# A change to a kernel

A Trainium2 kernel in raw Bass for eight cores. Each change is traced through the code before it is run; then its result is given, and at the end why.

## The inputs

From the reference program:

~~~python
D_MODEL = 2048
BATCH = 4
SEQ = 2048
DEPTH = 1
CHUNK = 64
Q_BLOCK = 128
SB_HEADS = 8
SB_HEAD_DIM = 128
SB_WIDTH = SB_HEADS * SB_HEAD_DIM
MLA_HEADS = 8
MLA_NOPE_DIM = 128
MLA_ROPE_DIM = 64
MLA_V_DIM = 128
MLA_Q_RANK = 512
MLA_KV_RANK = 256
MLA_QK_DIM = MLA_NOPE_DIM + MLA_ROPE_DIM
MLA_WIDTH = MLA_HEADS * MLA_V_DIM
MIX_WIDTH = SB_WIDTH + MLA_WIDTH
IN_COLS = 3 * SB_WIDTH + MLA_Q_RANK + MLA_KV_RANK + MLA_ROPE_DIM
D_FF = 5632
CONV_WIDTH = 3
ROPE_THETA = 10000.0
EPS = 1e-6
def setup_inputs(seed: int = 0) -> dict:
    key = jax.random.key(seed)
    ks = jax.random.split(key, 20)
    f32 = jnp.float32
    L = DEPTH
    def wt(k, shape, fan_in):
        return jax.random.normal(k, shape, f32) * fan_in ** -0.5
    def gain(k, shape):
        return 1.0 + 0.02 * jax.random.normal(k, shape, f32)
    x = jax.random.normal(ks[0], (BATCH, SEQ, D_MODEL), f32)
    positions = jnp.tile(jnp.arange(SEQ, dtype=jnp.int32)[None, :], (BATCH, 1))
    return {
        "x": x,
        "positions": positions,
        "g_attn_pre": gain(ks[1], (L, D_MODEL)),
        "w_in": wt(ks[2], (L, D_MODEL, IN_COLS), D_MODEL),
        "g_cq": gain(ks[3], (L, MLA_Q_RANK)),
        "w_uq": wt(ks[4], (L, MLA_Q_RANK, MLA_HEADS * MLA_QK_DIM), MLA_Q_RANK),
        "g_ckv": gain(ks[5], (L, MLA_KV_RANK)),
        "w_ukv": wt(ks[6], (L, MLA_KV_RANK, MLA_HEADS * (MLA_NOPE_DIM + MLA_V_DIM)), MLA_KV_RANK),
        "g_out_sb": gain(ks[7], (L, SB_WIDTH)),
        "g_out_mla": gain(ks[8], (L, MLA_WIDTH)),
        "w_o": wt(ks[9], (L, MIX_WIDTH, D_MODEL), MIX_WIDTH),
        "g_attn_post": gain(ks[10], (L, D_MODEL)),
        "g_ffn_pre": gain(ks[11], (L, D_MODEL)),
        "w_up": wt(ks[12], (L, D_MODEL, 2 * D_FF), D_MODEL),
        "conv_w": wt(ks[13], (L, CONV_WIDTH, 2 * D_FF), CONV_WIDTH),
        "conv_b": 0.02 * jax.random.normal(ks[14], (L, 2 * D_FF), f32),
        "w_down": wt(ks[15], (L, D_FF, D_MODEL), D_FF),
        "g_ffn_post": gain(ks[16], (L, D_MODEL)),
    }
~~~

## The kernel

This version passes the check below. Parts that the changes do not touch are left out, as marked.

~~~python
import math
import numpy as np
import ml_dtypes
import concourse.bass as bass
import concourse.mybir as mybir
from concourse.bass_utils import run_bass_kernel_spmd
F32 = mybir.dt.float32
BF16 = mybir.dt.bfloat16
I32 = mybir.dt.int32
AF = mybir.ActivationFunctionType
ALU = mybir.AluOpType
AX = mybir.AxisListType
PI = math.pi
D = 2048
S = 2048
NB = 4
CH = 258
CHP = 264
DFF = 5632
NCT = 44
EPS = 1e-6
NEG = -30000.0
CHUNKS = ([0, 2, 5, 7], [1, 3, 4, 6])
NKB = [4, 8, 12, 16]
GCQ, GCKV, GOSB, GOMLA, GPRE, CB, CW0, CW1, CW2, INVF, PHS, NG = 0, 4, 6, 14, 22, 38, 126, 214, 302, 390, 391, 392
IDB, ONES, NTRI, NCOM = 0, 1, 2, 3
SC_SB = 128 ** -0.5
SC_ML = 192 ** -0.5
NMS = 10
NMM = 14
class Arena:
    def __init__(self, nc, lo, hi):
        self.nc = nc
        self.free = [(lo, hi)]
        self.live = {}
        self.uid = 0
    def alloc(self, name, shape, dtype, top=False):
        bpe = 4 if dtype in (F32, I32) else 2
        n = 1
        for d in shape[1:]:
            n *= d
        size = (n * bpe + 31) // 32 * 32
        order = range(len(self.free) - 1, -1, -1) if top else range(len(self.free))
        for i in order:
            a, b = self.free[i]
            if b - a >= size:
                if top:
                    self.free[i] = (a, b - size)
                    a = b - size
                else:
                    self.free[i] = (a + size, b)
                self.uid += 1
                h = self.nc.alloc_sbuf_tensor_at(f"{name}_{self.uid}", list(shape), dtype, offset=a)
                self.live[name] = (a, size)
                return h
        raise RuntimeError(f"arena OOM for {name} size {size}; free={self.free}")
    def release(self, *names):
        for name in names:
            a, size = self.live.pop(name)
            self.free.append((a, a + size))
        self.free.sort()
        merged = []
        for a, b in self.free:
            if merged and merged[-1][1] == a:
                merged[-1] = (merged[-1][0], b)
            else:
                merged.append((a, b))
        self.free = [(a, b) for a, b in merged if b > a]
def msb_idx(s, kb):
    off = kb - (NKB[s] - 5)
    return None if off < 0 else 5 * (s // 2) + off
def mml_idx(s, kb):
    if s == 0:
        return kb
    off = kb - (NKB[s] - 5)
    return None if off < 0 else 4 + 5 * (s // 2) + off
def build_program():
    nc = bass.Bass("TRN2", target_bir_lowering=False)
    pe, act, dve, pool, sp = nc.tensor, nc.scalar, nc.vector, nc.gpsimd, nc.sync
    def din(name, shape, dtype=F32):
        return nc.dram_tensor(name, list(shape), dtype, kind="ExternalInput")
    x_p = din("x_p", [32, 128, 4, 256])
    x_own = din("x_own", [1024, D])
    x_halo = din("x_halo", [8, D])
    pos_ctx = din("pos_ctx", [1, S], I32)
    wk_d = din("wk_p", [8, 128, 16, 128])
    wv_d = din("wv_p", [4, 128, 16, 256])
    wq_d = din("wq_p", [8, 128, 16, 128])
    wckv_d = din("wckv_p", [128, 16, 256])
    wcq_d = din("wcq_p", [128, 16, 512])
    wkr_d = din("wkr_p", [128, 16, 128])
    wuq_d = din("wuq_p", [8, 128, 4, 256])
    wuk_d = din("wuk_p", [8, 128, 2, 128])
    wuv_d = din("wuv_p", [2, 128, 2, 512])
    w_o = din("w_o", [D, D])
    wup_d = din("wup_p", [NCT, 2, 128, 16, 128])
    wdn_d = din("wdn_p", [4, 11, 128, 4, 512])
    gp_d = din("gp", [128, NG])
    grow = din("grow", [3, D])
    cbf_d = din("cbf", [128, 4, 128], BF16)
    psum_d = din("pairsum", [128, 128])
    msb_d = din("msb", [128, NMS, CHP], BF16)
    mml_d = din("mml", [128, NMM, CHP], BF16)
    hf_d = din("hflag", [128, 8])
    sel_d = din("sel", [128, 8])
    out_d = nc.dram_tensor("out", [1024, D], F32, kind="ExternalOutput")
    x1s_d = nc.dram_tensor("x1s", [1024, D], F32)
    w_o_v = w_o.ap().rearrange("(k p) c -> p k c", p=128)
    def sem(name):
        return nc.alloc_semaphore(name)
    A = nc.alloc_sbuf_tensor
    cbf = A("cbf_s", [128, 4, 128], BF16)
    gp = A("gp_s", [128, NG], F32)
    pairsum = A("pairsum_s", [128, 128], F32)
    eps_t = A("eps_t", [128, 1], F32)
    ssA = A("ssA", [128, 52], F32)
    rsA = A("rsA", [128, 52], F32)
    ssF = A("ssF", [128, 32], F32)
    rsF = A("rsF", [128, 8], F32)
    hf = A("hf_s", [128, 8], F32)
    sel = A("sel_s", [128, 8], F32)
    ssq = A("ssq", [128, 2, 9], F32)
    rso = A("rso", [128, 2, 9], F32)
    psA = nc.alloc_psum_tensor("psA", [128, 4, 512], F32)
    psB = nc.alloc_psum_tensor("psB", [128, 4, 512], F32)
    def PST(i):
        return psA if i < 4 else psB
    def PS(i, lo, hi, p0=0, p1=128):
        return PST(i)[p0:p1, i % 4, lo:hi]
    def PSB(i):
        return PST(i)[:, i % 4, :].bitcast(BF16)
    def PSV(i, dims, off=0):
        return bass.AP(PST(i), (i % 4) * 512 + off, [[2048, 128]] + dims)
    mm = pe.matmul
    s_bar = sem("phase_barrier")
    passed = [0]
    def barrier():
        passed[0] += 1
        for e in (pe, act, dve, pool, sp):
            e.drain().then_inc(s_bar, 1)
            e.wait_ge(s_bar, 5 * passed[0])
    s_hf = sem("hflag_loaded")
    s_gp, s_cbf, s_const, s_cset = sem("gp_loaded"), sem("cbf_loaded"), sem("const_loaded"), sem("const_set")
    AR = Arena(nc, (nc.sbuf_base + 31) // 32 * 32, nc.sbuf_top)
    xT = AR.alloc("xT", [128, 16, S], BF16)
    xO = AR.alloc("xO", [128, 16, 4, CHP], BF16)
    ckvnT = AR.alloc("ckvnT", [128, 2, S], BF16)
    krT = AR.alloc("krT", [128, S], BF16)
    CSo = AR.alloc("CSo", [128, 4, CH], F32)
    wk = AR.alloc("wk", [128, 16, 128], BF16)
    wv = AR.alloc("wv", [128, 16, 256], BF16)
    kT = [AR.alloc("kT0", [128, S], BF16)]
    vv = [AR.alloc("vv0", [128, 16, 256], BF16)]
    wkr = AR.alloc("wkr", [128, 16, 128], BF16)
    wckv = AR.alloc("wckv", [128, 16, 256], BF16)
    NXA = 7
    xa = [AR.alloc(f"xa{i}", [128, 4, 256], F32) for i in range(NXA)]
    sq = [AR.alloc(f"sq{i}", [128, 4, 256], BF16) for i in range(3)]
    rsb = [AR.alloc(f"rsb{i}", [128, 256], F32) for i in range(2)]
    tmpi = AR.alloc("tmpi", [128, 512], I32)
    tang = AR.alloc("tang", [128, 512], F32)
    tflg = AR.alloc("tflg", [128, 512], F32)
    CS = [AR.alloc(f"CS{i}", [128, 512], F32) for i in range(2)]
    krt = AR.alloc("krt", [128, 512], F32)
    sqk = AR.alloc("sqk", [128, 4, CHP], BF16)
    rbk = AR.alloc("rbk", [128, 512], F32)
    s_pos, s_tab, s_sin = sem("pos_loaded"), sem("table_step"), sem("table_sin")
    s_xa = [sem(f"xa_loaded{i}") for i in range(NXA)]
    s_wkr, s_wckv, s_wk, s_wv, s_wq, s_wcq = (sem("wkr_loaded"), sem("wckv_loaded"), sem("wk_loaded"),
                                              sem("wv_loaded"), sem("wq_loaded"), sem("wcq_loaded"))
    s_sq, s_one, s_ln, s_rs, s_nrm = (sem("x_squared"), sem("x_summed"), sem("x_ln"), sem("x_rsqrt"), sem("x_normed"))
    s_ck, s_cks, s_ckl, s_ckll, s_ckr, s_ckn = (sem("ckv_matmul"), sem("ckv_squared"), sem("ckv_summed"), sem("ckv_ln"),
                                                sem("ckv_rsqrt"), sem("ckv_normed"))
    s_kr, s_krt, s_krs, s_krd = sem("kr_matmul"), sem("kr_rotated"), sem("kr_summed"), sem("kr_done")
    s_lo, s_sel, s_cso = sem("own_lower"), sem("own_selected"), sem("own_table")
    s_f0, s_f0e = sem("first_head_matmul"), sem("first_head_evac")
    s_cq, s_cqs, s_cql, s_cqll, s_cqr, s_cqn = (sem("cq_matmul"), sem("cq_squared"), sem("cq_summed"), sem("cq_ln"),
                                                sem("cq_rsqrt"), sem("cq_normed"))
    sp.dma_start(out=gp[:], in_=gp_d.ap()).then_inc(s_gp, 16)
    sp.dma_start(out=tmpi[:], in_=bass.AP(pos_ctx, 0, [[0, 128], [1, 512]])).then_inc(s_pos, 16)
    sp.dma_start(out=cbf[:], in_=cbf_d.ap()).then_inc(s_cbf, 16)
    pool.memset(eps_t[:], EPS).then_inc(s_cset, 1)
    pool.memset(ssA[:], 0.0).then_inc(s_cset, 1)
    pool.memset(rsA[:], 0.0).then_inc(s_cset, 1)
    pool.memset(ssq[:], 0.0).then_inc(s_cset, 1)
    F0 = []
    for n in range(4):
        F0 += [("K", n), ("V", 2 * n), ("V", 2 * n + 1)]
    F0 += [("Q", s) for s in range(4)]
    AR.release(*[f"xa{i}" for i in range(NXA)], "sq0", "sq1", "sq2")
    wcq = AR.alloc("wcq", [128, 16, 512], BF16)
    wq = AR.alloc("wq", [128, 16, 128], BF16)
    qT = [AR.alloc("qT0", [128, 4, CHP], BF16)]
    msk = AR.alloc("msk", [128, NMS, CHP], BF16)
    AR.release("wkr", "wckv")
    cqnT = AR.alloc("cqnT", [128, 4, 4, CHP], BF16)
    s_msk = sem("msb_loaded")
    def a_sp():
        def load(p):
            if p >= NXA:
                sp.wait_ge(s_nrm, p - NXA + 1)
            sp.dma_start(out=xa[p % NXA][:], in_=x_p.ap()[p]).then_inc(s_xa[p % NXA], 16)
        for p in range(4):
            load(p)
        sp.dma_start(out=sel[:], in_=sel_d.ap()).then_inc(s_const, 16)
        sp.dma_start(out=pairsum[:], in_=psum_d.ap()).then_inc(s_const, 16)
        sp.wait_ge(s_tab, 2)
        sp.dma_start(out=tmpi[:], in_=bass.AP(pos_ctx, 512, [[0, 128], [1, 512]])).then_inc(s_pos, 16)
        for p in range(4, 32):
            load(p)
            if p in (15, 23):
                n = p // 8 + 1
                sp.wait_ge(s_tab, 2 * n)
                sp.dma_start(out=tmpi[:], in_=bass.AP(pos_ctx, n * 512, [[0, 128], [1, 512]])).then_inc(s_pos, 16)
        sp.dma_start(out=hf[:], in_=hf_d.ap()).then_inc(s_hf, 16)
        sp.wait_ge(s_nrm, 32)
        sp.wait_ge(s_one, 32)
        sp.dma_start(out=msk[:], in_=msb_d.ap()).then_inc(s_msk, 16)
    def a_pool():
        pool.wait_ge(s_xa[3], 16)
        pool.dma_start(out=wckv[:], in_=wckv_d.ap(), max_dma_last_dim=8192).then_inc(s_wckv, 16)
        pool.dma_start(out=wkr[:], in_=wkr_d.ap(), max_dma_last_dim=8192).then_inc(s_wkr, 16)
        pool.dma_start(out=wk[:], in_=wk_d.ap()[0], max_dma_last_dim=8192).then_inc(s_wk, 16)
        pool.dma_start(out=wv[:], in_=wv_d.ap()[0], max_dma_last_dim=8192).then_inc(s_wv, 16)
        pool.wait_ge(s_nrm, 32)
        pool.wait_ge(s_one, 32)
        pool.dma_start(out=wcq[:], in_=wcq_d.ap(), max_dma_last_dim=8192).then_inc(s_wcq, 16)
        pool.dma_start(out=wq[:], in_=wq_d.ap()[0], max_dma_last_dim=8192).then_inc(s_wq, 16)
        pool.wait_ge(s_f0, F0.index(("K", 3)) + 1)
        pool.dma_start(out=wk[:], in_=wk_d.ap()[1], max_dma_last_dim=8192).then_inc(s_wk, 16)
        pool.wait_ge(s_f0, F0.index(("V", 7)) + 1)
        pool.dma_start(out=wv[:], in_=wv_d.ap()[1], max_dma_last_dim=8192).then_inc(s_wv, 16)
        pool.wait_ge(s_f0, len(F0))
        pool.dma_start(out=wq[:], in_=wq_d.ap()[1], max_dma_last_dim=8192).then_inc(s_wq, 16)
    def f0_parts(u):
        kind, n = F0[u]
        if kind == "K":
            return kT[0][:, n * 512:(n + 1) * 512], PS(6 + u % 2, 0, 512)
        if kind == "V":
            return vv[0][:, 2 * n:2 * n + 2, :], PSV(6 + u % 2, [[256, 2], [1, 256]])
        return qT[0][:, n, 0:CH], PS(6 + u % 2, 0, CH)
    def a_pe():
        def ones(g, q):
            if g >= 8:
                return
            p = 4 * g + q
            pe.wait_ge(s_sq, p + 1)
            if q == 0 and g >= 2:
                pe.wait_ge(s_ln, g - 1)
            for k in range(4):
                r = mm(PS(g % 2, 0, 256), cbf[:, ONES, :], sq[p % 3][:, k, :], start=(q == 0 and k == 0), stop=(q == 3 and k == 3))
            r.then_inc(s_one, 1)
        def first(u):
            kind, n = F0[u]
            if u >= 2:
                pe.wait_ge(s_f0e, u - 1)
            if kind == "K":
                pe.wait_ge(s_wk, 16)
                for k in range(16):
                    r = mm(PS(6 + u % 2, 0, 512), wk[:, k, :], xT[:, k, n * 512:(n + 1) * 512], start=(k == 0), stop=(k == 15))
            elif kind == "V":
                pe.wait_ge(s_wv, 16)
                for h in range(2):
                    for k in range(16):
                        r = mm(PS(6 + u % 2, 256 * h, 256 * h + 256), xT[:, k, (2 * n + h) * 128:(2 * n + h + 1) * 128], wv[:, k, :],
                               start=(k == 0), stop=(k == 15))
            else:
                pe.wait_ge(s_wq, 16)
                pe.wait_ge(s_sel, n + 1)
                for k in range(16):
                    r = mm(PS(6 + u % 2, 0, CH), wq[:, k, :], xO[:, k, n, 0:CH], start=(k == 0), stop=(k == 15))
            r.then_inc(s_f0, 1)
        def ckv(n, j):
            pe.wait_ge(s_wckv, 16)
            pe.wait_ge(s_nrm, 8 * n + 8)
            if n > 0:
                pe.wait_ge(s_ckn, 2 * (n - 1) + j + 1)
            for k in range(16):
                r = mm(PS(2 + j, 0, 512), wckv[:, k, j * 128:(j + 1) * 128], xT[:, k, n * 512:(n + 1) * 512], start=(k == 0), stop=(k == 15))
            r.then_inc(s_ck, 1)
        pe.wait_ge(s_cbf, 16)
        for g in range(2):
            for q in range(4):
                ones(g, q)
        for n in range(4):
            g = 2 * n + 2
            ckv(n, 0)
            ones(g, 0)
            ones(g, 1)
            ckv(n, 1)
            ones(g, 2)
            ones(g, 3)
            pe.wait_ge(s_wkr, 16)
            if n > 0:
                pe.wait_ge(s_krd, n)
            for k in range(16):
                r = mm(PS(5, 0, 512), wkr[:, k, :], xT[:, k, n * 512:(n + 1) * 512], start=(k == 0), stop=(k == 15))
            r.then_inc(s_kr, 1)
            pe.wait_ge(s_cks, 2 * n + 2)
            if n > 0:
                pe.wait_ge(s_ckll, n)
            mm(PS(4, 0, 512), cbf[:, ONES, :], sqk[:, 0:2, :].rearrange("p a b -> p (a b)")[:, 0:512], start=True, stop=False)
            mm(PS(4, 0, 512), cbf[:, ONES, :], sqk[:, 2:4, :].rearrange("p a b -> p (a b)")[:, 0:512], start=False, stop=True).then_inc(s_ckl, 1)
            ones(g + 1, 0)
            first(3 * n)
            ones(g + 1, 1)
            pe.wait_ge(s_const, 32)
            pe.wait_ge(s_krt, n + 1)
            mm(PS(5, 0, 512), pairsum[:], krt[:], start=True, stop=True).then_inc(s_krs, 1)
            first(3 * n + 1)
            ones(g + 1, 2)
            ones(g + 1, 3)
            first(3 * n + 2)
        pe.wait_ge(s_wcq, 16)
        pe.wait_ge(s_ckn, 8)
        pe.wait_ge(s_rs, 8)
        for s in range(4):
            pe.wait_ge(s_sel, s + 1)
            for j in range(4):
                if s > 0:
                    pe.wait_ge(s_cqn, 4 * (s - 1) + j + 1)
                for k in range(16):
                    r = mm(PS(j, 0, CH), wcq[:, k, j * 128:(j + 1) * 128], xO[:, k, s, 0:CH], start=(k == 0), stop=(k == 15))
                r.then_inc(s_cq, 1)
            first(12 + s)
            pe.wait_ge(s_cqs, 4 * (s + 1))
            if s == 0:
                pe.wait_ge(s_ckll, 4)
            else:
                pe.wait_ge(s_cqll, s)
            for j in range(4):
                r = mm(PS(4, 0, CH), cbf[:, ONES, :], sqk[:, j, 0:CH], start=(j == 0), stop=(j == 3))
            r.then_inc(s_cql, 1)
    def a_act():
        def square(g):
            if g >= 8:
                return
            for p in range(4 * g, 4 * g + 4):
                act.wait_ge(s_xa[p % NXA], 16 * (p // NXA + 1))
                if p >= 3:
                    act.wait_ge(s_one, p - 2)
                act.activation(sq[p % 3][:], xa[p % NXA][:], AF.Square).then_inc(s_sq, 1)
        def rsqrt(g):
            if g >= 8:
                return
            act.wait_ge(s_one, 4 * g + 4)
            if g >= 2:
                act.wait_ge(s_nrm, 4 * (g - 1))
            act.activation(rsb[g % 2][:], PS(g % 2, 0, 256), AF.Ln, scale=1.0 / D, bias=eps_t[:]).then_inc(s_ln, 1)
            act.wait_ge(s_ln, g + 1)
            act.activation(rsb[g % 2][:], rsb[g % 2][:], AF.Exp, scale=-0.5).then_inc(s_rs, 1)
        def sine(n):
            if n >= 4:
                return
            act.wait_ge(s_tab, 2 * n + 2)
            if n >= 2:
                act.wait_ge(s_krt, n - 1)
                act.wait_ge(s_cso, n - 1)
            act.activation(CS[n % 2][:], tang[:], AF.Sin).then_inc(s_sin, 1)
        def lower(n):
            act.wait_ge(s_nrm, 8 * n + 8)
            act.activation(xO[:, :, n, 2:CH], xT[:, :, 512 * n:512 * n + 256], AF.Identity, scale=sel[:, 4 + n:5 + n]).then_inc(s_lo, 1)
        def first(u):
            act.wait_ge(s_f0, u + 1)
            dst, src = f0_parts(u)
            if F0[u][0] == "Q":
                act.activation(dst, src, AF.Copy, scale=SC_SB).then_inc(s_f0e, 1)
            else:
                act.activation(dst, src, AF.Copy).then_inc(s_f0e, 1)
        act.wait_ge(s_cset, 4)
        sine(0)
        square(0)
        sine(1)
        rsqrt(0)
        square(1)
        rsqrt(1)
        act.wait_ge(s_const, 32)
        for n in range(4):
            g = 2 * n + 2
            square(g)
            for j in range(2):
                act.wait_ge(s_ck, 2 * n + j + 1)
                if n > 0 and j == 0:
                    act.wait_ge(s_ckl, n)
                act.activation(sqk[:, 2 * j:2 * j + 2, :].rearrange("p a b -> p (a b)")[:, 0:512], PS(2 + j, 0, 512), AF.Square).then_inc(s_cks, 1)
            rsqrt(g)
            lower(n)
            act.wait_ge(s_ckl, n + 1)
            if n > 0:
                act.wait_ge(s_ckn, 2 * n)
            act.activation(rbk[:], PS(4, 0, 512), AF.Ln, scale=1.0 / 256, bias=eps_t[:]).then_inc(s_ckll, 1)
            act.wait_ge(s_ckll, n + 1)
            act.activation(rbk[:], rbk[:], AF.Exp, scale=-0.5).then_inc(s_ckr, 1)
            square(g + 1)
            first(3 * n)
            act.wait_ge(s_krs, n + 1)
            act.activation(krT[:, n * 512:(n + 1) * 512], PS(5, 0, 512), AF.Copy).then_inc(s_krd, 1)
            first(3 * n + 1)
            rsqrt(g + 1)
            first(3 * n + 2)
            sine(n + 2)
        for s in range(4):
            for j in range(4):
                act.wait_ge(s_cq, 4 * s + j + 1)
                if j == 0:
                    act.wait_ge(s_ckl, 4)
                    if s > 0:
                        act.wait_ge(s_cql, s)
                act.activation(sqk[:, j, 0:CH], PS(j, 0, CH), AF.Square).then_inc(s_cqs, 1)
            first(12 + s)
            act.wait_ge(s_cql, s + 1)
            act.wait_ge(s_ckn, 8)
            if s > 0:
                act.wait_ge(s_cqn, 4 * s)
            act.activation(rbk[:, 0:CH], PS(4, 0, CH), AF.Ln, scale=1.0 / 512, bias=eps_t[:]).then_inc(s_cqll, 1)
            act.wait_ge(s_cqll, s + 1)
            act.activation(rbk[:, 0:CH], rbk[:, 0:CH], AF.Exp, scale=-0.5).then_inc(s_cqr, 1)
    s_ds, s_halo = sem("table_dve"), sem("own_halo")
    tstep, hstep = [0], [0]
    def a_dve():
        def table(n):
            def done(ins):
                ins.then_inc(s_ds, 1)
                tstep[0] += 1
                dve.wait_ge(s_ds, tstep[0])
            if n >= 4:
                return
            dve.wait_ge(s_pos, 16 * (n + 1))
            if n > 0:
                dve.wait_ge(s_sin, n)
            dve.tensor_scalar(tang[:], tmpi[:], gp[:, INVF:INVF + 1], gp[:, PHS:PHS + 1], ALU.mult, ALU.add).then_inc(s_ds, 1)
            tstep[0] += 1
            dve.wait_ge(s_ds, tstep[0])
            done(dve.tensor_scalar(tflg[:], tang[:], 1.0 / (2 * PI), None, ALU.mult))
            done(dve.tensor_copy(tmpi[:], tflg[:]))
            dve.tensor_copy(tflg[:], tmpi[:]).then_inc(s_tab, 1)
            dve.wait_ge(s_tab, 2 * n + 1)
            done(dve.scalar_tensor_tensor(tang[:], tflg[:], -2 * PI, tang[:], ALU.mult, ALU.add))
            done(dve.tensor_single_scalar(tflg[:], tang[:], PI, ALU.is_gt))
            done(dve.scalar_tensor_tensor(tang[:], tflg[:], -2 * PI, tang[:], ALU.mult, ALU.add))
            done(dve.tensor_single_scalar(tflg[:], tang[:], -PI, ALU.is_lt))
            dve.scalar_tensor_tensor(tang[:], tflg[:], 2 * PI, tang[:], ALU.mult, ALU.add).then_inc(s_tab, 1)
        def norm(g):
            if g >= 8:
                return
            dve.wait_ge(s_rs, g + 1)
            for p in range(4 * g, 4 * g + 4):
                for i in range(4):
                    k = 4 * (p % 4) + i
                    r = dve.scalar_tensor_tensor(xT[:, k, g * 256:(g + 1) * 256], xa[p % NXA][:, i, :], gp[:, GPRE + k:GPRE + k + 1],
                                                 rsb[g % 2][:], ALU.mult, ALU.mult)
                r.then_inc(s_nrm, 1)
        def select(n):
            u = sel[:, n:n + 1]
            lo = sel[:, 4 + n:5 + n]
            dve.wait_ge(s_nrm, 8 * n + 8)
            if n > 0:
                dve.tensor_scalar(xO[:, :, n, 0:2], xT[:, :, 512 * n - 2:512 * n], lo, None, ALU.mult).then_inc(s_halo, 1)
                dve.tensor_scalar(CSo[:, n, 0:2], CS[(n - 1) % 2][:, 510:512], lo, None, ALU.mult).then_inc(s_halo, 1)
            else:
                dve.memset(xO[:, :, n, 0:2], 0.0).then_inc(s_halo, 1)
                dve.memset(CSo[:, n, 0:2], 0.0).then_inc(s_halo, 1)
            dve.wait_ge(s_sin, n + 1)
            dve.tensor_scalar(CSo[:, n, 2:CH], CS[n % 2][:, 0:256], lo, None, ALU.mult).then_inc(s_halo, 1)
            dve.wait_ge(s_halo, 4 * n + 3)
            dve.scalar_tensor_tensor(xO[:, :, n, 0:2], xT[:, :, 512 * n + 254:512 * n + 256], u, xO[:, :, n, 0:2], ALU.mult, ALU.add).then_inc(s_halo, 1)
            dve.scalar_tensor_tensor(CSo[:, n, 0:2], CS[n % 2][:, 254:256], u, CSo[:, n, 0:2], ALU.mult, ALU.add)
            dve.scalar_tensor_tensor(CSo[:, n, 2:CH], CS[n % 2][:, 256:512], u, CSo[:, n, 2:CH], ALU.mult, ALU.add).then_inc(s_cso, 1)
            dve.wait_ge(s_lo, n + 1)
            dve.scalar_tensor_tensor(xO[:, :, n, 2:CH], xT[:, :, 512 * n + 256:512 * n + 512], u, xO[:, :, n, 2:CH], ALU.mult, ALU.add).then_inc(s_sel, 1)
        dve.wait_ge(s_gp, 16)
        table(0)
        table(1)
        dve.wait_ge(s_const, 32)
        norm(0)
        norm(1)
        for n in range(4):
            g = 2 * n + 2
            norm(g)
            dve.wait_ge(s_kr, n + 1)
            dve.wait_ge(s_sin, n + 1)
            if n > 0:
                dve.wait_ge(s_krs, n)
            dve.tensor_tensor(krt[:], PS(5, 0, 512), CS[n % 2][:], ALU.mult).then_inc(s_krt, 1)
            for j in range(2):
                dve.wait_ge(s_ckr, n + 1)
                dve.scalar_tensor_tensor(ckvnT[:, j, n * 512:(n + 1) * 512], PS(2 + j, 0, 512), gp[:, GCKV + j:GCKV + j + 1], rbk[:],
                                         ALU.mult, ALU.mult).then_inc(s_ckn, 1)
            norm(g + 1)
            select(n)
            table(n + 2)
        for s in range(4):
            dve.wait_ge(s_cqr, s + 1)
            for j in range(4):
                dve.scalar_tensor_tensor(cqnT[:, j, s, 0:CH], PS(j, 0, CH), gp[:, GCQ + j:GCQ + j + 1], rbk[:, 0:CH],
                                         ALU.mult, ALU.mult).then_inc(s_cqn, 1)
    a_sp()
    a_pool()
    a_pe()
    a_act()
    a_dve()
    barrier()
    AR.release("wcq", "rsb0", "rsb1", "tmpi", "tang", "tflg", "CS0", "CS1", "krt", "sqk", "rbk")
    kT.append(AR.alloc("kT1", [128, S], BF16))
    vv.append(AR.alloc("vv1", [128, 16, 256], BF16))
    qT.append(AR.alloc("qT1", [128, 4, CHP], BF16))
    oT_sb = AR.alloc("oT_sb", [128, 8, 4, CH], BF16)
    sqh = AR.alloc("sqh", [128, 4, CH], BF16)
    sqhH = AR.alloc("sqhH", [128, 4, 2], BF16)
    EZ = [AR.alloc(f"EZ{i}", [128, 2, CH], F32) for i in range(2)]
    SPt = [AR.alloc(f"SP{i}", [128, 2, CH], BF16) for i in range(2)]
    EC = AR.alloc("EC", [128, 2, CH], F32)
    Am = [AR.alloc(f"Am{i}", [128, 2, CH], BF16) for i in range(2)]
    ob = AR.alloc("ob", [128, 2, CH], F32)
    chain_a = [(3, kb) for kb in range(15, -1, -1)] + [(0, kb) for kb in range(3, -1, -1)]
    chain_b = [(2, kb) for kb in range(11, -1, -1)] + [(1, kb) for kb in range(7, -1, -1)]
    NT = 160
    def pair_of(t):
        return chain_a[t % 20], chain_b[t % 20]
    def completes(t):
        return [c for c in range(2) if pair_of(t)[c][1] == 0]
    ends = [[0, 0]]
    ncp = [0]
    for t in range(NT):
        ends.append([ends[-1][c] + (c in completes(t)) for c in range(2)])
        ncp.append(ncp[-1] + (t % 20 != 19))
    units = []
    for h in range(8):
        if h < 7:
            units += [(h, "K", n) for n in range(3)]
            if h > 0:
                units += [(h, "SS", h - 1)]
            units += [(h, "K", 3)] + [(h, "Q", n) for n in range(4)]
            if h < 6:
                units += [(h, "V", n) for n in (range(4) if h % 2 == 0 else range(4, 8))]
        else:
            units += [(h, "SS", h - 1)]
    unit_no = {u: i for i, u in enumerate(units)}
    COST = {"K": 0.2133, "Q": 0.1095, "V": 0.1115, "SS": 0.07}
    def unit_len(kind):
        return {"K": 16, "Q": 16, "V": 32, "SS": 9}[kind]
    def unit_sched():
        place = {}
        for h in range(8):
            mine = [u for u in units if u[0] == h]
            total = sum(unit_len(u[1]) * COST[u[1]] for u in mine)
            done = 0.0
            for u in mine:
                for i in range(unit_len(u[1])):
                    done += COST[u[1]]
                    if h == 7:
                        q = 10 + i // 4
                    else:
                        q = min(39, int(done / total * 37.999))
                    place.setdefault(20 * h * 2 + q, []).append((unit_no[u], i))
        return place
    place = unit_sched()
    s_pj, s_pje = sem("proj_matmul"), sem("proj_evac")
    s_z, s_ez, s_spl, s_c, s_cp = sem("z_matmul"), sem("exp_z"), sem("softplus"), sem("cum_matmul"), sem("cum_completed")
    s_ec, s_am, s_f = sem("exp_cum"), sem("weights"), sem("av_matmul")
    s_oc = [sem(f"osb_copied{c}") for c in range(2)]
    s_oe = [sem(f"osb_scaled{c}") for c in range(2)]
    s_oq = [sem(f"osb_squared{c}") for c in range(2)]
    s_oqh = sem("osb_halo_packed")
    def b_pool():
        for h in range(8):
            if h >= 2:
                pool.wait_ge(s_pj, unit_no[(h - 2, "K", 3)] + 1)
                pool.dma_start(out=wk[:], in_=wk_d.ap()[h], max_dma_last_dim=8192).then_inc(s_wk, 16)
                pool.wait_ge(s_pj, unit_no[(h - 2, "Q", 3)] + 1)
                pool.dma_start(out=wq[:], in_=wq_d.ap()[h], max_dma_last_dim=8192).then_inc(s_wq, 16)
                if h % 2 == 1 and h < 7:
                    pool.wait_ge(s_pj, unit_no[(h - 2, "V", 7)] + 1)
                    pool.dma_start(out=wv[:], in_=wv_d.ap()[(h + 1) // 2], max_dma_last_dim=8192).then_inc(s_wv, 16)
    def unit_mm(u, i):
        h, kind, n = units[u]
        b = 6 + u % 2
        if i == 0:
            if u >= 2:
                pe.wait_ge(s_pje, u - 1)
            if kind == "K":
                pe.wait_ge(s_wk, 16 * (h + 2))
            elif kind == "Q":
                pe.wait_ge(s_wq, 16 * (h + 2))
            elif kind == "V":
                pe.wait_ge(s_wv, 16 * (h // 2 + 2))
            else:
                pe.wait_ge(s_oqh, n + 1)
        if kind == "K":
            r = mm(PS(b, 0, 512), wk[:, i, :], xT[:, i, n * 512:(n + 1) * 512], start=(i == 0), stop=(i == 15))
        elif kind == "Q":
            r = mm(PS(b, 0, CH), wq[:, i, :], xO[:, i, n, 0:CH], start=(i == 0), stop=(i == 15))
        elif kind == "V":
            t, k = 2 * n + i // 16, i % 16
            r = mm(PS(b, 256 * (i // 16), 256 * (i // 16) + 256), xT[:, k, t * 128:(t + 1) * 128], wv[:, k, :], start=(k == 0), stop=(k == 15))
        elif i < 8:
            r = mm(PS(b, 2 * i, 2 * i + 2), sqh[:, i // 2, 2 + 128 * (i % 2):130 + 128 * (i % 2)], cbf[:, ONES, 0:2], start=True, stop=True)
        else:
            r = mm(PS(b, 16, 18, 0, 8), sqhH[:].rearrange("p a b -> p (a b)"), cbf[:, ONES, 0:2], start=True, stop=True)
        if i == unit_len(kind) - 1:
            r.then_inc(s_pj, 1)
    def unit_evac(u):
        h, kind, n = units[u]
        b = 6 + u % 2
        dve.wait_ge(s_pj, u + 1)
        if kind == "K":
            dve.wait_ge(s_z, 20 * h)
            dve.tensor_copy(kT[(h + 1) % 2][:, n * 512:(n + 1) * 512], PS(b, 0, 512)).then_inc(s_pje, 1)
        elif kind == "Q":
            dve.wait_ge(s_z, 20 * h)
            dve.tensor_scalar(qT[(h + 1) % 2][:, n, 0:CH], PS(b, 0, CH), SC_SB, None, ALU.mult).then_inc(s_pje, 1)
        elif kind == "V":
            dve.wait_ge(s_f, 20 * (h // 2 * 2))
            dve.tensor_copy(vv[(h // 2 + 1) % 2][:, 2 * n:2 * n + 2, :], PSV(b, [[256, 2], [1, 256]])).then_inc(s_pje, 1)
        else:
            if n > 0:
                dve.wait_ge(s_pje, unit_no[(n, "SS", n - 1)] + 1)
            dve.tensor_tensor(ssq[:, 0, 0:8], PSV(b, [[2, 8]]), ssq[:, 0, 0:8], ALU.add)
            dve.tensor_tensor(ssq[0:8, 0, 8:9], PS(b, 16, 17, 0, 8), ssq[0:8, 0, 8:9], ALU.add).then_inc(s_pje, 1)
    def b_pe():
        def z(t):
            h = t // 20
            if t % 20 == 0 and h > 0:
                last = unit_no[(h - 1, "V", 7 if h % 2 == 0 else 3)] if h < 7 else unit_no[(6, "Q", 3)]
                pe.wait_ge(s_pje, last + 1)
            if t >= 1:
                pe.wait_ge(s_ez, t)
            for c, (s, kb) in enumerate(pair_of(t)):
                mi = msb_idx(s, kb)
                r = mm(PS(c, 0, CH), kT[h % 2][:, kb * 128:(kb + 1) * 128], qT[h % 2][:, s, 0:CH], start=True, stop=(mi is None))
                if mi is not None:
                    r = mm(PS(c, 0, CH), cbf[:, IDB, :], msk[:, mi, 0:CH], start=False, stop=True)
            r.then_inc(s_z, 1)
        def complete(t):
            if t % 20 == 19:
                return
            pe.wait_ge(s_ec, t + 1)
            for c, (s, kb) in enumerate(pair_of(t)):
                if kb > 0:
                    r = mm(PS(2 + c, 0, CH), cbf[:, NCOM, :], SPt[t % 2][:, c, :], start=False, stop=True, skip_group_check=True)
            r.then_inc(s_cp, 1)
        def cumulate(t):
            pe.wait_ge(s_spl, t + 1)
            if t >= 1:
                pe.wait_ge(s_ec, t)
            for c, (s, kb) in enumerate(pair_of(t)):
                r = mm(PS(2 + c, 0, CH), cbf[:, NTRI, :], SPt[t % 2][:, c, :], start=(kb == NKB[s] - 1), stop=True, skip_group_check=True)
            r.then_inc(s_c, 1)
        def weigh(t):
            h = t // 20
            pe.wait_ge(s_am, t + 1)
            for c, (s, kb) in enumerate(pair_of(t)):
                first = kb == NKB[s] - 1
                if first and ends[t][c] > 0:
                    pe.wait_ge(s_oc[c], ends[t][c])
                r = mm(PS(4 + c, 0, CH), vv[h // 2 % 2][:, kb, (h % 2) * 128:(h % 2 + 1) * 128], Am[t % 2][:, c, :],
                       start=first, stop=(kb == 0))
            r.then_inc(s_f, 1)
# ... lines 659 to 705 left out
    def b_dve():
        def finished(q):
            for u, i in place.get(q, []):
                if i == unit_len(units[u][1]) - 1:
                    unit_evac(u)
        for t in range(NT + 3):
# ... lines 712 to 714 left out
            if e >= 0:
# ... lines 716 to 723 left out
                for c in completes(e):
                    dve.wait_ge(s_oc[c], ends[e + 1][c])
                    dve.tensor_scalar(oT_sb[:, e // 20, pair_of(e)[c][0], :], ob[:, c, :], gp[:, GOSB + e // 20:GOSB + e // 20 + 1], None,
                                      ALU.mult).then_inc(s_oe[c], 1)
            i = t - 1
# ... lines 729 to 746 left out
    barrier()
    AR.release("xT", "xO", "wk", "wv", "wq", "kT0", "kT1", "vv0", "vv1", "qT0", "qT1", "msk", "sqh", "sqhH",
               "EZ0", "EZ1", "SP0", "SP1", "EC", "Am0", "Am1", "ob")
    wo = AR.alloc("wo", [128, 16, D], BF16)
# ... lines 751 to 764 left out
    SLOTS = [3, 2, 1, 0]
# ... lines 766 to 784 left out
    def mslot(t):
        s, j = mhead[t % 20]
        return t // 20, s, j, 4 * (t // 20) + SLOTS.index(s)
# ... lines 788 to 794 left out
    def c_sp():
        sp.dma_start(out=mskm[:], in_=mml_d.ap()).then_inc(s_mml, 16)
# ... lines 797 to 834 left out
    def munit_evac(u, b):
# ... lines 836 to 842 left out
        elif kind == "qr":
            dve.tensor_tensor(qr[i][:, n, 0:CH], PS(b, 0, CH), CSo[:, n, :], ALU.mult).then_inc(s_mue, 1)
        elif kind == "kn":
            dve.tensor_copy(kn[i][:, n * 512:(n + 1) * 512], PS(b, 0, 512)).then_inc(s_mue, 1)
# ... lines 847 to 853 left out
    NP = 28
    def pro_bank(u):
        return 4 + u % 4
    def c_pe():
# ... lines 858 to 862 left out
        for t in range(NT + 2):
            if t < NT:
# ... lines 865 to 871 left out
                for e in range(2):
# ... lines 873 to 875 left out
                    mm(PS(b, 0, CH), kn[i][:, kb * 128:(kb + 1) * 128], qn[i][:, s, 0:CH], start=True, stop=False)
                    r = mm(PS(b, 0, CH), krT[:, kb * 128:(kb + 1) * 128], qr[i][:, s, 0:CH], start=False, stop=(mi is None))
                    if mi is not None:
                        r = mm(PS(b, 0, CH), cbf[:, IDB, :], mskm[:, mi, 0:CH], start=False, stop=True)
                r.then_inc(s_s, 1)
# ... lines 881 to 905 left out
    def last_of(t):
        s, j = mhead[t % 20]
        return j == NKB[s] // 2 - 1
# ... lines 909 to 932 left out
    def c_dve():
        for u in range(NP):
            munit_evac(u, pro_bank(u))
        for t in range(NT + 4):
            q = t - 2
            if 0 <= q < NT and last_of(q):
# ... lines 939 to 944 left out
                dve.wait_ge(s_om, c + 1)
                dve.tensor_scalar(oT_ml[:, h, s, :], om[c % 2][:], gp[:, GOMLA + h:GOMLA + h + 1], None, ALU.mult).then_inc(s_omg, 1)
            q = t - 3
            if q >= 0 and q % 20 == 19:
# ... lines 949 to 960 left out
    barrier()
    AR.release("cqnT", "ckvnT", "krT", "CSo", "mskm", "wuq0", "wuq1", "wuk0", "wuk1", "wuv0", "wuv1", "qn0", "qn1", "qr0", "qr1",
               "kn0", "kn1", "vm0", "vm1", "Pm0", "Pm1", "Pm2", "rd0", "rd1", "om0", "om1", "sqm", "sqmH")
    wu = [[AR.alloc(f"wu0_{hh}", [128, 16, 128], BF16) for hh in range(2)]]
# ... lines 965 to 972 left out
    ORDER = [8, 0, 1, 2, 3, 4, 5, 6, 7]
# ... lines 974 to 984 left out
    def rows(i):
        return 8 if ORDER[i] == 8 else 128
    def pool_load_wu(ct):
        i = ct % 3
        for hh in range(2):
            pool.dma_start(out=wu[i][hh][:], in_=wup_d.ap()[ct, hh]).then_inc(s_wu[i], 16)
# ... lines 991 to 993 left out
        def load_x(i):
            tb = ORDER[i]
            src = x_halo.ap() if tb == 8 else x_own.ap()[tb * 128:(tb + 1) * 128, :]
            if i >= 2:
                sp.wait_ge(s_ox1, i - 1)
            sp.dma_start(out=xr[i % 2][0:rows(i), :], in_=src).then_inc(s_xr[i % 2], 16)
# ... lines 1000 to 1010 left out
        def lhs(g, f, tb):
            o = (oT_sb, oT_ml)[g]
            if tb == 8:
                return oH[:, g, f, :]
            return o[:, f, tb // 2, 2 + 128 * (tb % 2):130 + 128 * (tb % 2)]
# ... lines 1016 to 1029 left out
        def turn(i):
            m = rows(i)
            pe.wait_ge(s_xn, i + 1)
            for q in range(4):
                e = 4 * i + q
                if e >= 2:
                    pe.wait_ge(s_h2D if q % 2 == 0 else s_h2A, (e - 2) // 2 + 1)
                for kk in range(4):
                    k = 4 * q + kk
                    r = pe.transpose(PSB(6 + q % 2)[:, kk * 128:kk * 128 + m], xnb[i % 2][0:m, k * 128:(k + 1) * 128], cbf[0:m, IDB, 0:m])
                r.then_inc(s_h2t, 1)
# ... lines 1041 to 1046 left out
    def h2_aps(i, q):
        b, tb = 6 + q % 2, ORDER[i]
        src = PSB(b)[:, 0:512].rearrange("p (a b) -> p a b", b=128)
        if tb < 8:
            off = 2 + 128 * (tb % 2)
            return h2T[:, 4 * q:4 * q + 4, tb // 2, off:off + 128], src
        return h2T[:, 4 * q:4 * q + 4, :, 0:2], src[:, :, 0:8].rearrange("p k (s j) -> p k s j", j=2)
# ... lines 1054 to 1058 left out
        def scaled(i):
            tb, m = ORDER[i], rows(i)
            for n in range(4):
                g = 4 * i + n
                act.wait_ge(s_om2, g + 1)
                if g >= 2:
                    act.wait_ge(s_y, g - 1)
                act.activation(tp[g % 2][0:m, :], PS(2 * (g % 3), 0, 512, 0, m), AF.Identity, scale=rso[0:m, 0, tb:tb + 1]).then_inc(s_tp, 1)
# ... lines 1067 to 1094 left out
        def summed(i):
            z, tb, m = i % 2, ORDER[i], rows(i)
            for n in range(4):
                g = 4 * i + n
                dve.wait_ge(s_tp, g + 1)
                if i >= 2 and n == 0:
                    dve.wait_ge(s_xsq, i - 1)
                    dve.wait_ge(s_xn, i - 1)
                    if i >= 3:
                        dve.wait_ge(s_x1[z], 16 * ((i - 3) // 2 + 1))
                dve.scalar_tensor_tensor(yv[z][0:m, n * 512:(n + 1) * 512], PS(2 * (g % 3) + 1, 0, 512, 0, m), rso[0:m, 1, tb:tb + 1],
                                         tp[g % 2][0:m, :], ALU.mult, ALU.add).then_inc(s_y, 1)
# ... lines 1107 to 1134 left out
    barrier()
    AR.release("wo", "oT_sb", "oT_ml", "gpost_b", "gffn_b", "xr0", "xr1", "yv0", "yv1", "xnb0", "xnb1", "tp0", "tp1", "oH")
    G = AR.alloc("G", [128, NCT, 1024], BF16, top=True)
    wdp = [AR.alloc(f"wdp{i}", [128, 4, 512], BF16, top=True) for i in range(4)]
# ... lines 1139 to 1142 left out
    Y = [AR.alloc(f"Y_{i}", [128, 4, 256], F32) for i in range(2)]
    Gg = AR.alloc("Gg", [128, 4, 256], F32)
    s_um, s_t2, s_t1, s_t0, s_ge, s_G = (sem("up_matmul"), sem("tap2"), sem("tap1"), sem("tap0"), sem("gelu"), sem("gated"))
    def e_pool():
        pool_load_wu(1)
        for ct in range(NCT):
            if ct + 2 < NCT:
                if ct >= 1:
                    pool.wait_ge(s_um, 8 * ct)
                pool_load_wu(ct + 2)
    def e_pe():
        for ct in range(NCT):
            i = ct % 3
            pe.wait_ge(s_wu[i], 32 * (ct // 3 + 1))
            for hh in range(2):
                if ct >= 1:
                    pe.wait_ge(s_t0, 2 * (ct - 1) + hh + 1)
                for s in range(4):
                    for k in range(16):
                        r = mm(PS(4 * hh + s, 0, CH), wu[i][hh][:, k, :], h2T[:, k, s, 0:CH], start=(k == 0), stop=(k == 15))
                    r.then_inc(s_um, 1)
# ... lines 1164 to 1177 left out
    def e_dve():
        for ct in range(NCT):
            for hh in range(2):
                n = 2 * ct + hh
                col = hh * NCT + ct
                U = PST(4 * hh)
# ... lines 1184 to 1207 left out
    def pool_load_wdp(n, cc):
        pool.dma_start(out=wdp[cc][:], in_=wdn_d.ap()[n, cc]).then_inc(s_wdp[cc], 16)
    for cc in range(4):
        pool_load_wdp(0, cc)
    barrier()
    AR.release("h2T", "A0_0", "A0_1", "A1_0", "A1_1", "Y_0", "Y_1", "Gg",
               "wu0_0", "wu0_1", "wu1_0", "wu1_1", "wu2_0", "wu2_1")
    wdp += [AR.alloc(f"wdp{i}", [128, 4, 512], BF16) for i in range(4, 11)]
# ... lines 1216 to 1224 left out
    def f_pool():
        for cc in range(4, 11):
            pool_load_wdp(0, cc)
        for n in range(1, 4):
            for cc in range(11):
                if cc < 10:
                    pool.wait_ge(s_dpc, 10 * (n - 1) + cc + 1)
                else:
                    pool.wait_ge(s_dm, 8 * n)
                pool_load_wdp(n, cc)
    def f_sp():
        sp.dma_start(out=gfp_b[:], in_=bass.AP(grow, 2 * D, [[0, 128], [1, D]])).then_inc(s_gfp, 16)
        def load(i):
            tb, half = i // 2, i % 2
            if i >= 3:
                sp.wait_ge(s_out[i % 3], 16 * (i // 3))
            sp.dma_start(out=xo[i % 3][:], in_=x1s_d.ap()[tb * 128:(tb + 1) * 128, half * 1024:(half + 1) * 1024]).then_inc(s_xo[i % 3], 16)
# ... lines 1242 to 1272 left out
    def f_act():
        for i in range(32):
            n, tb = i // 8, i % 8
            act.wait_ge(s_dm, i + 1)
            act.wait_ge(s_dq, i)
            act.activation(junkF[:], PS(tb, 0, 512), AF.Square, accum_out=ssF[:, 4 * tb + n:4 * tb + n + 1]).then_inc(s_dq, 1)
            if n == 3:
                act.wait_ge(s_dss, tb + 1)
                act.activation(rsF[:, tb:tb + 1], rsF[:, tb:tb + 1], AF.Ln, scale=1.0 / D, bias=eps_t[:]).then_inc(s_dl, 1)
                act.wait_ge(s_dl, tb + 1)
                act.activation(rsF[:, tb:tb + 1], rsF[:, tb:tb + 1], AF.Exp, scale=-0.5).then_inc(s_dr, 1)
# ... lines 1284 to 1315 left out
_NC_CACHE = {}
_PREP_ONLY = False
def _const_inputs():
    cbf = np.zeros((128, 4, 128), dtype=np.float32)
    cbf[:, 0, :] = np.eye(128)
    cbf[:, 1, :] = 1.0
    j = np.arange(128)[:, None]
    k = np.arange(128)[None, :]
    cbf[:, 2, :] = np.where(j >= k, -1.0, 0.0)
    cbf[:, 3, :] = np.where(j < k, -1.0, 0.0)
    pairsum = np.where(j % 64 == k % 64, 1.0, 0.0).astype(np.float32)
    return cbf.astype(ml_dtypes.bfloat16), pairsum
def _mask_pair(chunk, kb, real):
    col = np.arange(CH)
    qpos = np.where(col < 2, 256 * chunk - 2 + col, 256 * chunk + col - 2)
    valid = (qpos >= 0) if real else np.ones(CH, bool)
    kpos = 128 * kb + np.arange(128)
    m1 = kpos[:, None] >= qpos[None, :]
    m2 = ((kpos[:, None] // 64) > (qpos[None, :] // 64)) & valid[None, :]
    return np.where(m1, NEG, 0.0), np.where(m2, NEG, 0.0)
def _masks(r):
    msb = np.zeros((128, NMS, CHP), dtype=np.float32)
    mml = np.zeros((128, NMM, CHP), dtype=np.float32)
    for s in range(4):
        for kb in range(NKB[s]):
            m1, m2 = _mask_pair(CHUNKS[r][s], kb, True)
            i = msb_idx(s, kb)
            if i is not None:
                msb[:, i, 0:CH] = m1
            i = mml_idx(s, kb)
            if i is not None:
                mml[:, i, 0:CH] = m2
    return msb.astype(ml_dtypes.bfloat16), mml.astype(ml_dtypes.bfloat16)
def kernel(x, positions, g_attn_pre, w_in, g_cq, w_uq, g_ckv, w_ukv, g_out_sb, g_out_mla, w_o, g_attn_post,
# ... lines 1350 to 1370 left out
    def packed(w, c0, c1):
        return np.ascontiguousarray(w[:, c0:c1].reshape(w.shape[0] // 128, 128, c1 - c0).transpose(1, 0, 2))
# ... lines 1373 to 1393 left out
    for core in range(8):
# ... lines 1395 to 1408 left out
        m = dict(x_p=x_p, x_own=np.ascontiguousarray(x[b][idx]), x_halo=x_halo,
                 pos_ctx=np.ascontiguousarray(positions[b][None, :]), gp=gp, grow=grow, pairsum=pairsum,
                 cbf=cbf, msb=masks[r][0], mml=masks[r][1], hflag=hflag, sel=sel)
        m.update(weights)
# ... lines 1413 to 1419 left out
    for core in range(8):
# ... lines 1421 to 1424 left out
~~~

## The check

Each version is built for the chip and then run in the instruction-level simulator with its race detector on. The run must end, and the outputs must be finite and agree with the reference within bounds. A version can fail by a data race, a semaphore race, a deadlock, NaN or inf, wrong values, a read of memory that it has not written, or a refusal by the build. The simulator fills memory that was never written with NaN and refuses most reads of bytes that still belong to an earlier tile.

## Change 1, to the kernel above

~~~diff
--- before.py
+++ after.py
@@ -161,6 +161,7 @@
     tang = AR.alloc("tang", [128, 512], F32)
     tflg = AR.alloc("tflg", [128, 512], F32)
     CS = [AR.alloc(f"CS{i}", [128, 512], F32) for i in range(2)]
+    CSh = AR.alloc("CSh", [128, 2], F32)
     krt = AR.alloc("krt", [128, 512], F32)
     sqk = AR.alloc("sqk", [128, 4, CHP], BF16)
     rbk = AR.alloc("rbk", [128, 512], F32)
@@ -415,7 +416,7 @@
             act.activation(rbk[:, 0:CH], PS(4, 0, CH), AF.Ln, scale=1.0 / 512, bias=eps_t[:]).then_inc(s_cqll, 1)
             act.wait_ge(s_cqll, s + 1)
             act.activation(rbk[:, 0:CH], rbk[:, 0:CH], AF.Exp, scale=-0.5).then_inc(s_cqr, 1)
-    s_ds, s_halo = sem("table_dve"), sem("own_halo")
+    s_ds, s_halo, s_csh = sem("table_dve"), sem("own_halo"), sem("table_tail_kept")
     tstep, hstep = [0], [0]
     def a_dve():
         def table(n):
@@ -456,7 +457,8 @@
             dve.wait_ge(s_nrm, 8 * n + 8)
             if n > 0:
                 dve.tensor_scalar(xO[:, :, n, 0:2], xT[:, :, 512 * n - 2:512 * n], lo, None, ALU.mult).then_inc(s_halo, 1)
-                dve.tensor_scalar(CSo[:, n, 0:2], CS[(n - 1) % 2][:, 510:512], lo, None, ALU.mult).then_inc(s_halo, 1)
+                dve.wait_ge(s_csh, n)
+                dve.tensor_scalar(CSo[:, n, 0:2], CSh[:], lo, None, ALU.mult).then_inc(s_halo, 1)
             else:
                 dve.memset(xO[:, :, n, 0:2], 0.0).then_inc(s_halo, 1)
                 dve.memset(CSo[:, n, 0:2], 0.0).then_inc(s_halo, 1)
@@ -465,6 +467,7 @@
             dve.wait_ge(s_halo, 4 * n + 3)
             dve.scalar_tensor_tensor(xO[:, :, n, 0:2], xT[:, :, 512 * n + 254:512 * n + 256], u, xO[:, :, n, 0:2], ALU.mult, ALU.add).then_inc(s_halo, 1)
             dve.scalar_tensor_tensor(CSo[:, n, 0:2], CS[n % 2][:, 254:256], u, CSo[:, n, 0:2], ALU.mult, ALU.add)
+            dve.tensor_copy(CSh[:], CS[n % 2][:, 510:512]).then_inc(s_csh, 1)
             dve.scalar_tensor_tensor(CSo[:, n, 2:CH], CS[n % 2][:, 256:512], u, CSo[:, n, 2:CH], ALU.mult, ALU.add).then_inc(s_cso, 1)
             dve.wait_ge(s_lo, n + 1)
             dve.scalar_tensor_tensor(xO[:, :, n, 2:CH], xT[:, :, 512 * n + 256:512 * n + 512], u, xO[:, :, n, 2:CH], ALU.mult, ALU.add).then_inc(s_sel, 1)
@@ -500,7 +503,7 @@
     a_act()
     a_dve()
     barrier()
-    AR.release("wcq", "rsb0", "rsb1", "tmpi", "tang", "tflg", "CS0", "CS1", "krt", "sqk", "rbk")
+    AR.release("wcq", "rsb0", "rsb1", "tmpi", "tang", "tflg", "CS0", "CS1", "CSh", "krt", "sqk", "rbk")
     kT.append(AR.alloc("kT1", [128, S], BF16))
     vv.append(AR.alloc("vv1", [128, 16, 256], BF16))
     qT.append(AR.alloc("qT1", [128, 4, CHP], BF16))
~~~

### Trace

1. The hunks, in order:
   - `CSh = AR.alloc("CSh", [128, 2], F32)` is a new SBUF tensor between `CS` and `krt`.
   - `s_csh` is a new semaphore, "table_tail_kept".
   - In `select(n)` for n > 0, `dve.wait_ge(s_csh, n)` is added, and the halo of `CSo` is read from `CSh[:]` where it was read from `CS[(n - 1) % 2][:, 510:512]`.
   - Later in `select(n)`, `dve.tensor_copy(CSh[:], CS[n % 2][:, 510:512]).then_inc(s_csh, 1)` is added, between the two `CSo` accumulates.
   - "CSh" joins the release list after the barrier.

2. Space. `CSh` needs 8 bytes, padded to 32. The phase A arena peak, in bytes:
   - xT 65536, xO 33792, ckvnT 8192, krT 4096, CSo 4128: 115744.
   - wk, wv, kT0, vv0 add 24576; wkr and wckv add 12288: 152608.
   - xa 28672, sq 6144, rsb 2048: 189472.
   - tmpi, tang, tflg 6144; CS 4096; krt 2048; sqk 2112; rbk 2048: 205920.

   The fixed tensors (cbf 1024, gp 1568, pairsum 512, the rest under 1 KiB) add about 4000, giving about 209,900. The Trainium skill gives about 208 KiB usable, 212,992 bytes. About 3 KiB remains, and 32 bytes fit.

3. Do later allocations move? `wcq`, `wq`, `qT0` and `msk` (16384 + 4096 + 2112 + 5280 = 27872) go into the released xa/sq range of 34816, and `cqnT` (8448) into the 12288 of wkr and wckv. Both lie below `CSh`. At the phase B release, `CSh` sits between CS1 and krt, and it is released with them, so the range from rsb0 to the top merges into one hole as before. No fragment is left behind.

4. Operands. Source and destination are both [128, 2] F32 in SBUF, from partition 0, at multiples of 4 bytes. `lo` is a [128, 1] F32 scalar. These are legal DVE operands.

5. Who writes `CSh` before its first read? `select(0)` takes the memset branch and does not read it. It copies `CS[0][:, 510:512]` after `dve.wait_ge(s_sin, 1)`, so the columns hold the finished sine of block 0. `select(1)` waits `s_csh >= 1`; that increment is on the copy itself. `select(2)` waits 2 and `select(3)` waits 3, one increment per earlier trip. All increments are on DVE, earlier in its own queue, so there is no cycle and no foreign increment. The same-engine read after write therefore has its semaphore.

6. Can the copy in `select(n)` overwrite `CSh` before this trip's read is done? The read increments `s_halo`. Before the copy stands `dve.wait_ge(s_halo, 4 * n + 3)`. At n = 1, four increments come from trip 0 and three from trip 1: xO halo, CSo halo, CSo body. The value 7 requires all three, so the read is complete. At n = 3 the value is 15, with the same composition. Closed.

7. Can ACT overwrite `CS[n % 2]` under the copy? `sine(n + 2)` writes it after `act.wait_ge(s_cso, n + 1)`. `s_cso` is raised by the `CSo[:, n, 2:CH]` accumulate issued directly after the copy. The Trainium skill's VectorE page says the DVE queue is strict FIFO and the next op does not start until the pipe empties, so the copy's read of its input precedes that completion. Its warning concerns same-engine reads of fresh results, not this input read. `sine(2)` waits 1 and `sine(3)` waits 2. Closed.

8. Are the values right? In the old read, `select(1)` used `CS[0]`. But `sine(2)` needs only `s_krt >= 1`, `s_cso >= 1` and table(2), which follows `select(0)`. On ACT it precedes `rsqrt(4)`, on which DVE's `norm(4)` waits before `select(1)`. So the old code read block 2's tail (positions 1534, 1535) in place of 510, 511. The copy now keeps the block n tail before that overwrite: `select(1)` gets 510, 511, and `select(2)` gets 1022, 1023. For n = 3 the copy has no reader and does no harm. The change corrects two halo columns, so values move towards the reference.

9. Neighbours. The accumulate before the copy writes `CSo[:, n, 0:2]`, the copy writes `CSh`, and the one after writes `CSo[:, n, 2:CH]`; these are disjoint. `s_halo` counts are unchanged at four per trip, and the RMW of `CSo` still waits for its first write. After the barrier nothing uses `CSh`. The semaphore total cannot be formed from the printed lines; it grows by one.

10. Forecast: no fault was found. The riskiest new access is the copy's read of `CS[n % 2]` against `sine(n + 2)`, closed by `act.wait_ge(s_cso, n - 1)` in `sine`. The version should pass.

Verdict before the run: it passes the check (chance of passing: 95 in 100).

### Result

The version passed the check. It also gave the right result on a Trainium2 chip.

## Why change 1 passed

A near version failed with a data race:

~~~text
RaceCondition: Single-core race (core 0)
READ(CSh_29_71) without proper synchronization with prior op WRITE(CSh_29_71) which is DVE instruction #195, but this READ is only synchronized with DVE instructions through #192.
Prior Instruction I-1864 : DVE TensorCopy out=[dt.float32@CSh_29_71_set:[[2, 128], [1, 2]]] in=[dt.float32@CS0_27_69_set+510:[[512, 128], [1, 2]]] 
[cut]
~~~

From that version to this one:

~~~diff
--- before.py
+++ after.py
@@ -417,5 +417,5 @@
             act.wait_ge(s_cqll, s + 1)
             act.activation(rbk[:, 0:CH], rbk[:, 0:CH], AF.Exp, scale=-0.5).then_inc(s_cqr, 1)
-    s_ds, s_halo = sem("table_dve"), sem("own_halo")
+    s_ds, s_halo, s_csh = sem("table_dve"), sem("own_halo"), sem("table_tail_kept")
     tstep, hstep = [0], [0]
     def a_dve():
@@ -458,4 +458,5 @@
             if n > 0:
                 dve.tensor_scalar(xO[:, :, n, 0:2], xT[:, :, 512 * n - 2:512 * n], lo, None, ALU.mult).then_inc(s_halo, 1)
+                dve.wait_ge(s_csh, n)
                 dve.tensor_scalar(CSo[:, n, 0:2], CSh[:], lo, None, ALU.mult).then_inc(s_halo, 1)
             else:
@@ -467,5 +468,5 @@
             dve.scalar_tensor_tensor(xO[:, :, n, 0:2], xT[:, :, 512 * n + 254:512 * n + 256], u, xO[:, :, n, 0:2], ALU.mult, ALU.add).then_inc(s_halo, 1)
             dve.scalar_tensor_tensor(CSo[:, n, 0:2], CS[n % 2][:, 254:256], u, CSo[:, n, 0:2], ALU.mult, ALU.add)
-            dve.tensor_copy(CSh[:], CS[n % 2][:, 510:512])
+            dve.tensor_copy(CSh[:], CS[n % 2][:, 510:512]).then_inc(s_csh, 1)
             dve.scalar_tensor_tensor(CSo[:, n, 2:CH], CS[n % 2][:, 256:512], u, CSo[:, n, 2:CH], ALU.mult, ALU.add).then_inc(s_cso, 1)
             dve.wait_ge(s_lo, n + 1)
~~~

The easiest place to break was the new producer and consumer pair on one engine: `dve.tensor_copy(CSh[:], CS[n % 2][:, 510:512])` in one `select`, then the read of `CSh[:]` in the next. For the checker, queue order alone does not count, as the message shows, and the VectorE page likewise says its DRAIN makes no same-engine read-after-write safe. `.then_inc(s_csh, 1)` and `dve.wait_ge(s_csh, n)` close it, at values 1, 2 and 3.

The near version lacks both. Counting DVE instructions from the printed code puts #195 at the copy in `select(2)`, which fits the `CS0` source; #192 is that trip's `CSo[:, n, 2:CH]` scale, the last one covered by `dve.wait_ge(s_halo, 4 * n + 3)` at 11. The message as shown does not print the reader; the only read of `CSh` after that copy is the one in `select(3)`. After `select(0)` and `select(1)`, `table(2)` and `table(3)` wait on later `s_ds` counts, which likely ordered those copies. `table(4)` returns at once, `norm(8)` does too, and no other wait before the read covers #195.

The overwrite of `CSh` is held by the same `s_halo` wait, and that of `CS` by `act.wait_ge(s_cso, n - 1)`.

The trace in hindsight. Step 5 decided it: one increment per earlier trip, waits 1, 2, 3, and the statement that the read after write "has its semaphore". The near version confirms that this pair is needed. Step 10 ranked the `CS` overwrite as riskiest; the run of the near version broke at `CSh` instead.

Step 7 is false in "the next op does not start until the pipe empties" as a general rule: the VectorE page adds that an op which is not held starts earlier. Step 7 also names the wrong page for the strict FIFO queue, which the PSUM page states. The pass settles the `CS` overwrite for the checker.

The recounted sums hold: 205920 bytes, `s_halo` values 7 and 15. Step 8's stale tail (1534, 1535 for `select(1)`) follows from the code, and this version no longer has it. No deciding step rested on left-out lines.

To carry over. When a DVE value is kept in a small buffer for a later trip, check that each read stands behind an explicit drain or a wait that covers the copy, such as one on a count raised by the copy itself or by a later DVE compute instruction. Check the last trips too, where helpers such as `table(4)` and `norm(8)` return early and their incidental waits vanish.
